# A change to a kernel

A Trainium2 kernel in Tile for eight cores. Each change is traced through the code before it is run; then its result is given, and at the end why.

## The inputs

From the reference program:

~~~python
D_MODEL = 2048
BATCH = 1
SEQ = 256
DEPTH = 2
CHUNK = 64
N_MIXERS = 2
N_GDN_LAYERS = (DEPTH + 1) // 2
N_S5_LAYERS = DEPTH // 2
GDN_K_HEADS = 16
GDN_V_HEADS = 32
GDN_HEAD_K = 128
GDN_HEAD_V = 128
GDN_CONV = 4
GDN_KEY_DIM = GDN_K_HEADS * GDN_HEAD_K
GDN_VAL_DIM = GDN_V_HEADS * GDN_HEAD_V
GDN_CONV_DIM = 2 * GDN_KEY_DIM + GDN_VAL_DIM
GDN_PROJ_DIM = GDN_CONV_DIM + GDN_VAL_DIM + 2 * GDN_V_HEADS
S5_GROUP_CH = 16
S5_GROUPS = D_MODEL // S5_GROUP_CH
S5_STATE = 64
FF_DIM = 4 * D_MODEL
PLE_DIM = 256
NORM_EPS = 1e-6
L2_EPS = 1e-6
kernel_name = 'hybrid_gdn_s5_stream_encoder'
~~~

The reference program's inputs, by name, type and shape, before any split over the cores:

~~~text
x: bfloat16 [1, 256, 2048]
p: bfloat16 [2, 1, 256, 256]
norm_mix: bfloat16 [2, 2048]
norm_mlp: bfloat16 [2, 2048]
norm_ple: bfloat16 [2, 2048]
norm_final: bfloat16 [2048]
gdn_w_in: bfloat16 [1, 2048, 12352]
gdn_conv_w: bfloat16 [1, 4, 8192]
gdn_a_log: bfloat16 [1, 32]
gdn_dt_bias: bfloat16 [1, 32]
gdn_o_norm: bfloat16 [1, 128]
gdn_w_out: bfloat16 [1, 4096, 2048]
s5_w_in: bfloat16 [1, 2048, 2048]
s5_lam_re: bfloat16 [1, 128, 64]
s5_lam_im: bfloat16 [1, 128, 64]
s5_log_step: bfloat16 [1, 128]
s5_b_re: bfloat16 [1, 128, 64, 16]
s5_b_im: bfloat16 [1, 128, 64, 16]
s5_c_re: bfloat16 [1, 128, 16, 64]
s5_c_im: bfloat16 [1, 128, 16, 64]
s5_d: bfloat16 [1, 2048]
s5_w_out: bfloat16 [1, 2048, 4096]
mlp_w_up: bfloat16 [2, 2048, 8192]
mlp_w_down: bfloat16 [2, 8192, 2048]
ple_w_proj: bfloat16 [2, 256, 2048]
ple_w_gate: bfloat16 [2, 2048, 2048]
~~~

## The kernel

This version passes the check below. Parts that the changes do not touch are left out, as marked.

~~~python
import math
import concourse.bass as bass
from concourse import mybir
AF = mybir.ActivationFunctionType
ALU = mybir.AluOpType
BF = mybir.dt.bfloat16
F32 = mybir.dt.float32
I32 = mybir.dt.int32
PSUM = bass.MemoryType.PSUM
G8 = [list(range(8))]
MESH = ("core_a", "core_b", "hbm")
P = 128
D = 2048
EPS = 1e-6
# ... lines 15 to 36 left out
def bc(ap, axis, n):
    a = ap.unsqueeze(axis)
    shape = list(a.shape)
    shape[axis] = n
    return a.to_broadcast(shape)
def kernel(tc, ins, outs):
    nc = tc.nc
    V, A, T, PL, SY = nc.vector, nc.scalar, nc.tensor, nc.gpsimd, nc.sync
    out = outs[0]
    pid = SY.partition_id()
    pa = A.partition_id()
    from contextlib import ExitStack
    with ExitStack() as es:
        cp = es.enter_context(tc.tile_pool(name="const", bufs=1))
        wp = es.enter_context(tc.tile_pool(name="wts", bufs=1))
        ges = ExitStack()
        banks = {"m": ges.enter_context(tc.tile_pool(name="pm", bufs=3, space=PSUM)),
                 "g": ges.enter_context(tc.tile_pool(name="pg", bufs=5, space=PSUM))}
        def mmbank(h=None):
            p = banks["m"] if h is None else banks["m"][h]
            return p.tile([P, 512], F32, name="mmb", tag="mm")
        def gbank(dtype=F32, h=None):
            p = banks["g"] if h is None else banks["g"][h]
            return p.tile([P, 512 if dtype == F32 else 1024], dtype, name="gb", tag="g")
        ap_ = ges.enter_context(tc.tile_pool(name="gdn", bufs=1))
        pools = {"tmp": ges.enter_context(tc.tile_pool(name="gtmp", bufs=2))}
        def tmp(shape, dtype, tag, bufs=None):
            return pools["tmp"].tile(shape, dtype, name=tag, tag=tag, bufs=bufs)
        def ftmp(shape, nm):
            return tmp(shape, F32, "f", 3) if math.prod(shape) > 128 * 256 else tmp(shape, F32, "e", 4)
        wba_all = ap_.tile([P, 16, 64], BF, name="wba_all")
        cdiag = ap_.tile([P, 32, P], BF, name="cdiag")
        pre = ap_.tile([P, 8, 260], BF, name="pre")
        bb = ap_.tile([P, 2, 16, 16], F32, name="bb")
        Cc = ap_.tile([P, 2, 16, 16], F32, name="Cc")
        brow = ap_.tile([P, 2, 16, 16], BF, name="brow")
        crw = ap_.tile([P, 2, 2, 2, 64], BF, name="crw")
        lamr = ap_.tile([16, 2, 2, 64], BF, name="lamr")
        lsb = ap_.tile([P, 16], BF, name="lsb")
        ALs = ap_.tile([P, 2, 4, 4, P], BF, name="ALs")
# ... lines 77 to 80 left out
        wkq = wp.tile([P, 8320], BF, name="wkq", tag="w01")
        w_in = [wkq[:, 0:4096].rearrange("p (k c) -> p k c", k=16), wkq[:, 4096:8192].rearrange("p (k c) -> p k c", k=16)]
        for i in range(2, 6):
            wv = wp.tile([P, 16, 256], BF, name=f"wv{i}", tag=f"w{i}")
            w_in.append(wv[:])
        wsrc = ins["gdn_w_in"][0].rearrange("(k p) c -> p k c", p=P)
        SY.dma_start(out=w_in[0], in_=wsrc[:, :, bass.ds(pid * 256 + 2048, 256)])
        SY.dma_start(out=w_in[1], in_=wsrc[:, :, bass.ds(pid * 256, 256)])
        SY.dma_start(out=wba_all[:], in_=wsrc[:, :, 12288:12352])
        for i in range(2):
            SY.dma_start(out=w_in[2 + i],
                         in_=wsrc[:, :, bass.ds(pid * 512 + 4096 + i * 256, 256)])
        for i in range(2):
            SY.dma_start(out=w_in[4 + i],
# ... lines 95 to 106 stand in the diff
        for i, nm in enumerate(("s5_lam_re", "s5_lam_im")):
# ... lines 108 to 113 stand in the diff
        PL.affine_select(out=identf[:], in_=identf[:], pattern=[[-1, P]], compare_op=ALU.not_equal,
                         fill=1.0, base=0, channel_multiplier=1)
        ident = cp.tile([P, P], BF, name="ident")
        V.tensor_copy(ident[:], identf[:])
        ones = cp.tile([P, P], BF, name="ones")
        V.memset(ones[:], 1.0)
        onesf = ap_.tile([P, P], F32, name="onesf")
        V.memset(onesf[:], 1.0)
        Uf = cp.tile([P, P], F32, name="Uf")
        PL.affine_select(out=Uf[:], in_=onesf[:], pattern=[[1, P]], compare_op=ALU.is_ge,
                         fill=0.0, base=0, channel_multiplier=-1)
        lowc = ap_.tile([P, P], BF, name="lowc")
        PL.affine_select(out=lowc[:], in_=ones[:], pattern=[[-1, P]], compare_op=ALU.is_ge,
                         fill=0.0, base=0, channel_multiplier=1)
        lows = ap_.tile([P, P], BF, name="lows")
        PL.affine_select(out=lows[:], in_=ones[:], pattern=[[-1, P]], compare_op=ALU.is_gt,
                         fill=0.0, base=0, channel_multiplier=1)
        def blockmask(dst, bs, src):
            nb = P // bs
            PL.affine_select(out=dst, in_=src, pattern=[[-bs, nb], [0, bs]], compare_op=ALU.is_ge,
                             fill=0.0, base=0, channel_multiplier=1)
            PL.affine_select(out=dst, in_=dst, pattern=[[bs, nb], [0, bs]], compare_op=ALU.is_ge,
                             fill=0.0, base=bs - 1, channel_multiplier=-1)
        msk = ap_.tile([P, 4, P], BF, name="msk")
        for i, bs in enumerate((16, 32, 64)):
            blockmask(msk[:, i, :], bs, lows[:])
        mL = ap_.tile([P, 4, P], BF, name="mL")
        V.tensor_copy(mL[:, 0, :], msk[:, 0, :])
        V.tensor_tensor(out=mL[:, 1, :], in0=msk[:, 1, :], in1=msk[:, 0, :], op=ALU.subtract)
        V.tensor_tensor(out=mL[:, 2, :], in0=msk[:, 2, :], in1=msk[:, 1, :], op=ALU.subtract)
# ... lines 144 to 154 stand in the diff
        g_fin = cst2[:, 8:10]
        d_col = cst2[:, 10:12]
        g_mix1 = cst2[:, 12:14]
        def rsqrt(dst, src, n, tag):
            y = tmp([P, n], F32, tag + "y", 3)
            V.tensor_scalar(out=y[:].bitcast(I32), in0=src.bitcast(I32), scalar1=-0.5,
                            scalar2=float(0x5F3759DF), op0=ALU.mult, op1=ALU.add)
            xh = tmp([P, n], F32, tag + "x")
            V.tensor_scalar(out=xh[:], in0=src, scalar1=-0.5, scalar2=None, op0=ALU.mult)
            for it in range(3):
                a = tmp([P, n], F32, tag + "a")
                V.tensor_tensor(out=a[:], in0=y[:], in1=y[:], op=ALU.mult)
                V.tensor_tensor(out=a[:], in0=a[:], in1=xh[:], op=ALU.mult)
                y2 = dst if it == 2 else tmp([P, n], F32, tag + "y", 3)[:]
                V.scalar_tensor_tensor(out=y2, in0=a[:], scalar=1.5, in1=y[:], op0=ALU.add, op1=ALU.mult)
                if it < 2:
                    class _Y:
                        def __init__(s, v): s.v = v
                        def __getitem__(s, k): return s.v
                    y = _Y(y2)
        def rowb(col, ps_slice):
            T.matmul(ps_slice, lhsT=col.to_broadcast([P, P]), rhs=identf[:], start=True, stop=True)
        xT = wp.tile([P, 16, 256], BF, name="xT", tag="oB1")
        for h in range(2):
            for q in range(2):
                pt = gbank(BF)
                for k in range(8):
                    T.transpose(pt[:, k * P:(k + 1) * P], xs[:, h, (q * 8 + k) * P:(q * 8 + k + 1) * P], ident[:])
                V.tensor_tensor(out=xT[:, q * 8:(q + 1) * 8, h * P:(h + 1) * P],
                                in0=pt[:].rearrange("p (k t) -> p k t", k=8),
                                in1=bc(g_mix0[:, q * 8:(q + 1) * 8], 2, P), op=ALU.mult)
        xss = ap_.tile([P, 2, 2], F32, name="xss")
        for h in range(2):
            for q in range(2):
                junk = tmp([P, 1024], BF, "t2k", 4)
                A.activation(junk[:], xs[:, h, q * 1024:(q + 1) * 1024], AF.Square, accum_out=xss[:, h, q:q + 1])
        xms = ap_.tile([P, 2], F32, name="xms")
        V.tensor_tensor(out=xms[:], in0=xss[:, :, 0], in1=xss[:, :, 1], op=ALU.add)
        V.tensor_scalar(out=xms[:], in0=xms[:], scalar1=1.0 / D, scalar2=EPS, op0=ALU.mult, op1=ALU.add)
        r0 = ap_.tile([P, 2], F32, name="r0")
        rsqrt(r0[:], xms[:], 2, "r0")
        r0row = ap_.tile([P, 256], F32, name="r0row")
        pr = gbank()
# ... lines 198 to 488 stand in the diff
        def s5t(shape, nm, dtype=F32):
            return ap_.tile(shape, dtype, name=nm)
        lam = s5t([P, 2, 16], "lam")
        pl_ = gbank(BF)
        for i in range(2):
            T.transpose(pl_[:, i * 16:(i + 1) * 16], lamr[:, i, :, :].rearrange("p a b -> p (a b)"), ident[0:16, 0:16])
        V.tensor_copy(lam[:].rearrange("p a b -> p (a b)"), pl_[:, 0:32])
        lre, lim = lam[:, 0, :], lam[:, 1, :]
        stp = s5t([P, 16], "stp")
        A.activation(stp[:], lsb[:], AF.Exp)
        ar = s5t([P, 16], "ar")
        ai = s5t([P, 16], "ai")
        V.tensor_tensor(out=ar[:], in0=lre, in1=stp[:], op=ALU.mult)
        V.tensor_tensor(out=ai[:], in0=lim, in1=stp[:], op=ALU.mult)
# ... lines 503 to 508 left out
        V.tensor_scalar(out=kk_[:], in0=ai[:], scalar1=1.0 / (2 * math.pi), scalar2=MAGIC, op0=ALU.mult, op1=ALU.add)
        V.tensor_scalar(out=kk_[:], in0=kk_[:], scalar1=-MAGIC, scalar2=None, op0=ALU.add)
        red = s5t([P, 16], "red")
        V.scalar_tensor_tensor(out=red[:], in0=kk_[:], scalar=-6.28125, in1=ai[:], op0=ALU.mult, op1=ALU.add)
        V.scalar_tensor_tensor(out=red[:], in0=kk_[:], scalar=-(2 * math.pi - 6.28125), in1=red[:], op0=ALU.mult,
                               op1=ALU.add)
        V.tensor_scalar(out=red[:], in0=red[:], scalar1=-3.1415925, scalar2=3.1415925, op0=ALU.max, op1=ALU.min)
# ... lines 516 to 519 left out
        V.tensor_tensor(out=sh[:], in0=sh[:], in1=sh[:], op=ALU.mult)
        V.tensor_scalar(out=u1[:, 0, :], in0=sh[:], scalar1=-2.0, scalar2=1.0, op0=ALU.mult, op1=ALU.add)
# ... lines 522 to 543 left out
        V.tensor_tensor(out=den[:], in0=lre, in1=lre, op=ALU.mult)
        V.tensor_tensor(out=t_[:], in0=lim, in1=lim, op=ALU.mult)
        V.tensor_tensor(out=den[:], in0=den[:], in1=t_[:], op=ALU.add)
        V.reciprocal(den[:], den[:])
        il = s5t([P, 2, 16], "il")
        V.tensor_tensor(out=il[:, 0, :], in0=lre, in1=den[:], op=ALU.mult)
        V.scalar_tensor_tensor(out=il[:, 1, :], in0=lim, scalar=-1.0, in1=den[:], op0=ALU.mult, op1=ALU.mult)
        nre = s5t([P, 16], "nre")
        V.tensor_scalar(out=nre[:], in0=L[:, 0, :, 1], scalar1=-1.0, scalar2=None, op0=ALU.add)
# ... lines 553 to 580 left out
        cmul(u2[:, 0, :], u2[:, 1, :], (u1[:, 0, :], u1[:, 1, :]), (u1[:, 0, :], u1[:, 1, :]), [P, 16], PL, "u2")
        cmul(u4[:, 0, 0, :], u4[:, 1, 0, :], (u2[:, 0, :], u2[:, 1, :]), (u2[:, 0, :], u2[:, 1, :]), [P, 16], PL, "u4")
        PL.memset(cosT[:, :, 0:1], 1.0)
        PL.memset(sinT[:, :, 0:1], 0.0)
        for k in range(6):
            n = 1 << k
            ub = (bc(u4[:, 0, k, :], 2, n), bc(u4[:, 1, k, :], 2, n))
            cmul(cosT[:, :, n:2 * n], sinT[:, :, n:2 * n], (cosT[:, :, 0:n], sinT[:, :, 0:n]), ub, [P, 16, n], PL,
                 f"ph{k}")
            if k < 5:
                cmul(u4[:, 0, k + 1, :], u4[:, 1, k + 1, :], (u4[:, 0, k, :], u4[:, 1, k, :]),
# ... lines 592 to 597 stand in the diff
        hT = []
        pt = gbank(BF)
        for h in range(2):
            for j in range(2):
                T.transpose(pt[:, (h * 2 + j) * P:(h * 2 + j + 1) * P], xsl[:, h, j * P:(j + 1) * P], ident[:])
        for h in range(2):
            t = cp.tile([P, 2, P], F32, name=f"hT{h}", tag=f"hT{h}", bufs=2)
            V.tensor_copy(t[:], pt[:, h * 256:(h + 1) * 256].rearrange("p (j t) -> p j t", j=2))
            hT.append(t)
        for h in range(2):
            S = st[h]
            pv_ = gbank(BF)
            for hd in range(4):
# ... lines 611 to 616 left out
        def gdn_out(h, pO):
            sq = tmp([P, 4, P], BF, "sq")
# ... lines 619 to 646 left out
        for kh in range(2):
# ... lines 648 to 650 left out
        for hd in range(4):
# ... lines 652 to 657 left out
        for hd in range(4):
# ... lines 659 to 664 left out
        def sumsq(h, pl):
            sq = tmp([P, 2, P], BF, f"q{h}", 4)
# ... lines 667 to 672 left out
        def send_h(h, g):
            pl = tmp([P, 258], BF, f"q{h}", 4)
# ... lines 675 to 699 left out
        def stage_wout(h):
            ps = mmbank(h)
# ... lines 702 to 708 left out
        def stage_mlp(h, rc, up, dn):
            act = ap_.tile([P, 8, P], BF, name=f"act{h}", tag=f"act{h}")
            for grp in range(2):
                ps = mmbank(h)
# ... lines 713 to 725 left out
            for dg in range(4):
                ps = mmbank(h)
# ... lines 728 to 736 left out
        def stage_red(h, rs, r2row):
            ps = mmbank(h)
# ... lines 739 to 746 left out
        def prep_ple(l, pw, pl):
            pt = gbank(BF, 0)
# ... lines 749 to 753 left out
            ps = mmbank(0)
# ... lines 755 to 761 left out
        def stage_gate(h, rc, gw, pp):
            rr = norm_row(h, rc)
            ps = mmbank(h)
# ... lines 765 to 779 left out
        lp = es.enter_context(tc.tile_pool(name="late", bufs=1, reuse_waits="tile"))
        ap_ = lp
        pools["tmp"] = es.enter_context(tc.tile_pool(name="ltmp", bufs=2, reuse_waits="tile"))
# ... lines 783 to 789 left out
        SY.dma_start(out=s5wi[:], in_=ins["s5_w_in"][0].rearrange("(k p) c -> p k c", p=P))
# ... lines 791 to 795 left out
        def stage_s5(h, rc):
            rr = norm_row(h, rc)
            ps = mmbank(h)
# ... lines 799 to 807 left out
            for j in range(2):
                for g in range(8):
                    c0 = (j * 8 + g) * 32
# ... lines 811 to 857 left out
            pl = tmp([P, 256], BF, f"q{h}", 4)
# ... lines 859 to 862 left out
        def stage_s5out(h, rg):
            ps = mmbank(h)
# ... lines 865 to 912 left out
        PL.affine_select(out=mask8[:], in_=ones[:, 0:8], pattern=[[-16, 8]], compare_op=ALU.is_ge, fill=0.0, base=0,
                         channel_multiplier=1)
        PL.affine_select(out=mask8[:], in_=mask8[:], pattern=[[16, 8]], compare_op=ALU.is_ge, fill=0.0, base=15,
                         channel_multiplier=-1)
# ... lines 917 to 937 left out
        PL.affine_select(out=Jm[:], in_=Jm[:], pattern=[[-1, P]], compare_op=ALU.not_equal, fill=1.0, base=-64,
                         channel_multiplier=1)
        PL.affine_select(out=Jm[:], in_=Jm[:], pattern=[[-1, P]], compare_op=ALU.not_equal, fill=-1.0, base=64,
                         channel_multiplier=1)
# ... lines 942 to 964 left out
~~~

## The check

Each version is built for the chip and then run in the instruction-level simulator with its race detector on. The run must end, and the outputs must be finite and agree with the reference within bounds. A version can fail by a data race, a semaphore race, a deadlock, NaN or inf, wrong values, a read of memory that it has not written, or a refusal by the build. The simulator fills memory that was never written with NaN and refuses most reads of bytes that still belong to an earlier tile. Tile gives a tile its slot at its first write; tiles of one tag take their slots in the order in which the code first writes them, while other ready work may be reordered; a deadlock over slots is found when the kernel is built.

## Change 1, to the kernel above

~~~diff
--- before.py
+++ after.py
@@ -95,12 +95,13 @@
                          in_=wsrc[:, :, bass.ds(pid * 512 + 8192 + i * 256, 256)])
         xsl = ap_.tile([P, 2, 256], BF, name="xsl")
         crow = ap_.tile([64, P], BF, name="crow")
-        A.dma_start(out=crow[0:16, :], in_=ins["norm_mix"][0].rearrange("(k p) -> k p", p=P))
+        crow0 = ap_.tile([16, P], BF, name="crow0")
+        A.dma_start(out=crow0[:], in_=ins["norm_mix"][0].rearrange("(k p) -> k p", p=P))
         conv = ins["gdn_conv_w"][0]
-        for r0_, J, base, mul in ((17, 2, 2048, 256), (25, 2, 0, 256), (33, 4, 4096, 512)):
-            for j in range(J):
-                A.dma_start(out=crow[r0_ + 4 * j:r0_ + 4 * j + 4, :], in_=conv[:, bass.ds(pa * mul + base + j * P, P)])
-        A.dma_start(out=crow[16:17, :], in_=ins["gdn_o_norm"][:, :])
+        for r0_, J, base, mul in ((0, 2, 2048, 256), (8, 2, 0, 256), (16, 4, 4096, 512)):
+            A.dma_start(out=crow[r0_:r0_ + 4 * J, :].rearrange("(t j) p -> t j p", t=4),
+                        in_=conv[:, bass.ds(pa * mul + base, J * P)].rearrange("t (j p) -> t j p", p=P))
+        A.dma_start(out=crow[32:33, :], in_=ins["gdn_o_norm"][:, :])
         alog = cp.tile([P, 2, 4], BF, name="alog")
         A.dma_start(out=alog[:, 0, :], in_=ins["gdn_a_log"][0].partition_broadcast(P))
         A.dma_start(out=alog[:, 1, :], in_=ins["gdn_dt_bias"][0].partition_broadcast(P))
@@ -108,6 +109,12 @@
             for u in range(2):
                 PL.dma_start(out=lamr[:, i, u, :], in_=ins[nm][0])
         PL.dma_start(out=lsb[:], in_=ins["s5_log_step"][0].partition_broadcast(P))
+        for i, nm in enumerate(("s5_b_re", "s5_b_im")):
+            for u in range(2):
+                PL.dma_start(out=brow[u * 64:(u + 1) * 64, i, :, :], in_=ins[nm][0].rearrange("g p c -> p g c"))
+        for i, nm in enumerate(("s5_c_re", "s5_c_im")):
+            for u in range(2):
+                PL.dma_start(out=crw[:, i, :, u, :], in_=ins[nm][0].rearrange("(j g) c p -> (g c) j p", j=2))
         crow2 = ap_.tile([16, P], BF, name="crow2")
         identf = cp.tile([P, P], F32, name="identf")
         PL.memset(identf[:], 0.0)
@@ -144,11 +151,11 @@
         V.tensor_tensor(out=mL[:, 3, :], in0=lows[:], in1=msk[:, 2, :], op=ALU.subtract)
         cst = cp.tile([P, 64], F32, name="cst")
         pst = gbank(BF)
-        T.transpose(pst[:, 0:49], crow[0:49, :], ident[0:49, 0:49])
-        V.tensor_copy(cst[:, 0:49], pst[:, 0:49])
+        T.transpose(pst[:, 0:16], crow0[:], ident[0:16, 0:16])
+        V.tensor_copy(cst[:, 0:16], pst[:, 0:16])
         g_mix0 = cst[:, 0:16]
-        o_col = cst[:, 16:17]
-        cvw = cst[:, 17:49]
+        cvw = cst[:, 16:48]
+        o_col = cst[:, 48:49]
         cst2 = cp.tile([P, 14], F32, name="cst2")
         g_mlp = [cst2[:, 0:2], cst2[:, 2:4]]
         g_ple = [cst2[:, 4:6], cst2[:, 6:8]]
@@ -198,291 +205,14 @@
         for h in range(2):
             rowb(r0[:, h:h + 1], pr[:, h * P:(h + 1) * P])
         V.tensor_copy(r0row[:], pr[:, 0:256])
-        for i in range(16):
-            V.tensor_scalar(out=cdiag[:, i, :], in0=ident[:], scalar1=cvw[:, i:i + 1], scalar2=None, op0=ALU.mult)
-        for i in range(16, 32):
-            PL.tensor_scalar(out=cdiag[:, i, :], in0=ident[:], scalar1=cvw[:, i:i + 1], scalar2=None, op0=ALU.mult)
-        V.memset(pre[:, :, 0:4], 0.0)
-        qkv = ap_.tile([P, 8, 256], BF, name="qkv")
-        zs = ap_.tile([P, 4, 256], BF, name="zs")
-        def proj(pair, ps):
-            for t in range(2):
-                for k in range(16):
-                    T.matmul(ps[:, t * 256:(t + 1) * 256], lhsT=w_in[pair][:, k, t * P:(t + 1) * P], rhs=xT[:, k, :],
-                             start=(k == 0), stop=(k == 15))
-        r0b = bc(r0row[:], 1, 2)
-        def project(pair):
-            ps = mmbank()
-            proj(pair, ps)
-            ps3 = ps[:].rearrange("p (t n) -> p t n", t=2)
-            if pair < 4:
-                V.tensor_tensor(out=pre[:, pair * 2:pair * 2 + 2, 4:260], in0=ps3, in1=r0b, op=ALU.mult)
-                pc = mmbank()
-                for t in range(2):
-                    ti = pair * 2 + t
-                    for tap in range(4):
-                        T.matmul(pc[:, t * 256:(t + 1) * 256], lhsT=cdiag[:, ti * 4 + tap, :],
-                                 rhs=pre[:, ti, 1 + tap:257 + tap], start=(tap == 0), stop=(tap == 3))
-                th = tmp([P, 512], F32, "t2k", 4)
-                A.activation(th[:], pc[:], AF.Tanh, scale=0.5)
-                V.scalar_tensor_tensor(out=qkv[:, pair * 2:pair * 2 + 2, :].rearrange("p a b -> p (a b)"),
-                                       in0=th[:], scalar=1.0, in1=pc[:], op0=ALU.add, op1=ALU.mult)
-            else:
-                zr = tmp([P, 512], F32, "t2k", 4)
-                V.tensor_tensor(out=zr[:].rearrange("p (t n) -> p t n", t=2), in0=ps3, in1=r0b, op=ALU.mult)
-                th = tmp([P, 512], F32, "t2k", 4)
-                A.activation(th[:], zr[:], AF.Tanh, scale=0.5)
-                zt = tmp([P, 512], F32, "t2k", 4)
-                V.scalar_tensor_tensor(out=zt[:], in0=th[:], scalar=1.0, in1=zr[:], op0=ALU.add, op1=ALU.mult)
-                V.tensor_scalar(out=zs[:, (pair - 4) * 2:(pair - 4) * 2 + 2, :].rearrange("p a b -> p (a b)"),
-                                in0=zt[:], scalar1=o_col[:, 0:1], scalar2=0.5, op0=ALU.mult, op1=ALU.mult)
-        for pair in range(2):
-            project(pair)
-        wba = ap_.tile([P, 16, 8], BF, name="wba")
-        pv = V.partition_id()
-        V.tensor_copy(wba[:, :, 0:4], wba_all[:, :, bass.ds(pv * 4, 4)])
-        V.tensor_copy(wba[:, :, 4:8], wba_all[:, :, bass.ds(pv * 4 + 32, 4)])
-        pba = gbank()
-        for h in range(2):
-            for k in range(16):
-                T.matmul(pba[:, h * 8:(h + 1) * 8], lhsT=xT[:, k, h * P:(h + 1) * P], rhs=wba[:, k, :],
-                         start=(k == 0), stop=(k == 15))
-        ba = ap_.tile([P, 2, 8], F32, name="ba")
-        for h in range(2):
-            V.tensor_scalar(out=ba[:, h, :], in0=pba[:, h * 8:(h + 1) * 8], scalar1=r0[:, h:h + 1], scalar2=None,
-                            op0=ALU.mult)
-        beta = ap_.tile([P, 2, 4], F32, name="beta")
-        A.activation(beta[:], ba[:, :, 0:4], AF.Tanh, scale=0.5)
-        V.tensor_scalar(out=beta[:], in0=beta[:], scalar1=0.5, scalar2=0.5, op0=ALU.mult, op1=ALU.add)
-        nbeta = ap_.tile([P, 2, 4], F32, name="nbeta")
-        V.tensor_scalar(out=nbeta[:], in0=beta[:], scalar1=-1.0, scalar2=None, op0=ALU.mult)
-        hbeta = ap_.tile([P, 2, 4], F32, name="hbeta")
-        V.tensor_scalar(out=hbeta[:], in0=beta[:], scalar1=0.5, scalar2=None, op0=ALU.mult)
-        gg = ap_.tile([P, 2, 4], F32, name="gg")
-        sa = ap_.tile([P, 2, 4], F32, name="sa")
-        sb_ = ap_.tile([P, 2, 4], F32, name="sb_")
-        V.tensor_tensor(out=sa[:], in0=ba[:, :, 4:8], in1=bc(alog[:, 1, :], 1, 2), op=ALU.add)
-        V.tensor_scalar(out=sb_[:], in0=sa[:], scalar1=-1.0, scalar2=None, op0=ALU.mult)
-        V.tensor_tensor(out=sb_[:], in0=sb_[:], in1=sa[:], op=ALU.min)
-        ea = ap_.tile([P, 4], F32, name="ea")
-        A.activation(ea[:], alog[:, 0, :], AF.Exp)
-        A.activation(sb_[:], sb_[:], AF.Exp)
-        A.activation(sb_[:], sb_[:], AF.Ln, bias=1.0)
-        V.scalar_tensor_tensor(out=sa[:], in0=sa[:], scalar=0.0, in1=sb_[:], op0=ALU.max, op1=ALU.add)
-        V.scalar_tensor_tensor(out=gg[:], in0=sa[:], scalar=-1.0, in1=bc(ea[:], 1, 2), op0=ALU.mult, op1=ALU.mult)
-        def allgather(o, i, h):
-            with tc.collective(replica_groups=G8, shared_outs=[o], sems=1, stream=f"s{h}") as cc:
-                (recv,) = cc.sems
-                inc = cc.remote_dma_broadcast_einops(o, i, remote_sem=recv, repeat="R p f -> S p R f")
-                cc.wait_inc(recv, inc, acquire=[o])
-        def alltoall(o, i, h):
-            with tc.collective(replica_groups=G8, shared_outs=[o], sems=1, stream=f"s{h}") as cc:
-                (recv,) = cc.sems
-                inc = cc.remote_dma_broadcast_einops(o, i, remote_sem=recv, rearrange="R p S f -> S p R f")
-                cc.wait_inc(recv, inc, acquire=[o])
-        kq = qkv[:, 0:4, :]
-        rkq = ap_.tile([P, 2, 4], F32, name="rkq")
-        pss = gbank()
-        for h in range(2):
-            sq = tmp([P, 4, P], BF, "sq")
-            A.activation(sq[:], kq[:, :, h * P:(h + 1) * P], AF.Square, scale=0.5)
-            for t in range(4):
-                T.matmul(pss[:, h * 4 + t:h * 4 + t + 1], lhsT=sq[:, t, :], rhs=ones[:, 0:1], start=True, stop=True)
-        sse = ap_.tile([P, 8], F32, name="sse")
-        V.tensor_scalar(out=sse[:], in0=pss[:, 0:8], scalar1=EPS, scalar2=None, op0=ALU.add)
-        rsqrt(rkq[:].rearrange("p a b -> p (a b)"), sse[:], 8, "rk")
-        V.tensor_scalar(out=rkq[:, :, 0:2], in0=rkq[:, :, 0:2], scalar1=0.5, scalar2=None, op0=ALU.mult)
-        V.tensor_scalar(out=rkq[:, :, 2:4], in0=rkq[:, :, 2:4], scalar1=0.5 * 128 ** -0.5, scalar2=None, op0=ALU.mult)
-        pgc = gbank()
-        for h in range(2):
-            T.matmul(pgc[:, h * 4:h * 4 + 4], lhsT=Uf[:], rhs=gg[:, h, :], start=True, stop=True)
-        gc = ap_.tile([P, 2, 4], F32, name="gc")
-        V.tensor_copy(gc[:].rearrange("p a b -> p (a b)"), pgc[:, 0:8])
-        nbeg = ap_.tile([P, 4], F32, name="nbeg")
-        A.activation(nbeg[:], gc[:, 1, :], AF.Exp)
-        V.tensor_tensor(out=nbeg[:], in0=nbeg[:], in1=nbeta[:, 1, :], op=ALU.mult)
-        st = [dict(), dict()]
-        for h in range(2):
-            S = st[h]
-            tsl = slice(h * P, (h + 1) * P)
-            prr = gbank()
-            for t in range(4):
-                rowb(rkq[:, h, t:t + 1], prr[:, t * P:(t + 1) * P])
-            kqn = ap_.tile([P, 4, P], BF, name=f"kqn{h}")
-            V.tensor_tensor(out=kqn[:], in0=prr[:].rearrange("p (t n) -> p t n", t=4), in1=kq[:, :, tsl], op=ALU.mult)
-            S["kqn"] = kqn
-            pR = gbank()
-            for hd in range(4):
-                T.matmul(pR[:, hd * P:(hd + 1) * P], lhsT=gg[:, h, hd:hd + 1].to_broadcast([P, P]), rhs=Uf[:],
-                         start=True, stop=True)
-            dec = tmp([P, 4, P], F32, "t2k", 4)
-            for hd in range(4):
-                V.tensor_scalar(out=dec[:, hd, :], in0=pR[:, hd * P:(hd + 1) * P], scalar1=gc[:, h, hd:hd + 1],
-                                scalar2=0.0, op0=ALU.subtract, op1=ALU.max)
-            if h == 1:
-                egr = ap_.tile([P, 4, P], BF, name="egr")
-                A.activation(egr[:], pR[:].rearrange("p (a b) -> p a b", a=4), AF.Exp)
-            else:
-                dl = ap_.tile([P, 4], F32, name="dl")
-                V.tensor_tensor(out=dl[:], in0=pR[:, 127:512:128], in1=gc[:, 0, :], op=ALU.subtract)
-                A.activation(dl[:], dl[:], AF.Exp)
-            decb = tmp([P, 4, P], BF, "decb")
-            A.activation(decb[:], dec[:], AF.Exp, scale=-1.0)
-            pkk = gbank()
-            for kh in range(2):
-                T.matmul(pkk[:, kh * P:(kh + 1) * P], lhsT=kqn[:, kh, :], rhs=kqn[:, kh, :], start=True, stop=True)
-            for kh in range(2):
-                T.matmul(pkk[:, (2 + kh) * P:(3 + kh) * P], lhsT=kqn[:, 2 + kh, :], rhs=kqn[:, kh, :],
-                         start=True, stop=True)
-            An = tmp([P, 4, P], BF, "An")
-            for hd in range(4):
-                V.scalar_tensor_tensor(out=An[:, hd, :], in0=pkk[:, (hd // 2) * P:(hd // 2 + 1) * P],
-                                       scalar=nbeta[:, h, hd:hd + 1], in1=decb[:, hd, :], op0=ALU.mult, op1=ALU.mult)
-            QK = tmp([P, 4, P], BF, "QK")
-            for kh in range(2):
-                V.tensor_tensor(out=QK[:, 2 * kh:2 * kh + 2, :],
-                                in0=bc(pkk[:, (2 + kh) * P:(3 + kh) * P], 1, 2),
-                                in1=decb[:, 2 * kh:2 * kh + 2, :], op=ALU.mult)
-            PL.tensor_tensor(out=QK[:], in0=QK[:], in1=bc(lowc[:], 1, 4), op=ALU.mult)
-            lev = []
-            for i in range(4):
-                AL = ALs[:, h, i, :, :]
-                eng = PL if i >= 2 else V
-                eng.tensor_tensor(out=AL, in0=An[:], in1=bc(mL[:, i, :], 1, 4), op=ALU.mult)
-                lev.append(AL)
-            S["lev"] = lev
-            pq = gbank(BF)
-            for hd in range(4):
-                T.transpose(pq[:, hd * P:(hd + 1) * P], QK[:, hd, :], ident[:])
-            QKT = ap_.tile([P, 4, P], BF, name=f"QKT{h}")
-            A.activation(QKT[:].rearrange("p a b -> p (a b)"), pq[:, 0:512], AF.Copy)
-            S["QKT"] = QKT
-            Mt = lev[0]
-            pt = gbank(BF)
-            for hd in range(4):
-                T.transpose(pt[:, hd * P:(hd + 1) * P], Mt[:, hd, :], ident[:])
-            M1 = ap_.tile([P, 4, P], BF, name=f"M1_{h}")
-            A.activation(M1[:].rearrange("p a b -> p (a b)"), pt[:, 0:512], AF.Copy)
-            S["M"], S["Mt"] = M1, Mt
-            if h == 0:
-                pkt = gbank(BF)
-                for kh in range(2):
-                    T.transpose(pkt[:, kh * P:(kh + 1) * P], kqn[:, kh, :], ident[:])
-                kd = ap_.tile([P, 4, P], BF, name="kd")
-                for hd in range(4):
-                    V.tensor_scalar(out=kd[:, hd, :], in0=pkt[:, (hd // 2) * P:(hd // 2 + 1) * P],
-                                    scalar1=dl[:, hd:hd + 1], scalar2=None, op0=ALU.mult)
-            else:
-                qg = ap_.tile([P, 4, P], BF, name="qg")
-                for kh in range(2):
-                    V.tensor_tensor(out=qg[:, 2 * kh:2 * kh + 2, :], in0=bc(kqn[:, 2 + kh, :], 1, 2),
-                                    in1=egr[:, 2 * kh:2 * kh + 2, :], op=ALU.mult)
-        def mm4(lhs, rhs, both=None):
-            ps = gbank()
-            for hd in range(4):
-                T.matmul(ps[:, hd * P:(hd + 1) * P], lhsT=lhs[:, hd, :], rhs=rhs[:, hd, :], start=True, stop=True)
-            return ps[:].rearrange("p (a b) -> p a b", a=4)
-        identb = bc(ident[:], 1, 4)
-        scr = wp.tile([P, 8320], BF, name="scr", tag="w01")
-        scr_n = [0]
-        def newt(nm):
-            if scr_n[0] < 16:
-                scr_n[0] += 1
-                o = (scr_n[0] - 1) * 512
-                return scr[:, o:o + 512].rearrange("p (a b) -> p a b", a=4)
-            return tmp([P, 4, P], BF, "nw", 10)
-        for h in range(2):
-            S = st[h]
-            IM = newt("IM"); V.tensor_tensor(out=IM[:], in0=S["M"][:], in1=identb, op=ALU.add)
-            S["IM"] = IM
-        for h in range(2):
-            S = st[h]
-            p1 = mm4(S["Mt"], S["M"])
-            M2 = newt("M2"); V.tensor_copy(M2[:], p1)
-            p2 = mm4(S["M"], S["Mt"])
-            M2t = newt("M2t"); A.activation(M2t[:], p2, AF.Copy)
-            I2t = newt("I2t"); V.tensor_tensor(out=I2t[:], in0=M2t[:], in1=identb, op=ALU.add)
-            S["M2"], S["M2t"], S["I2t"] = M2, M2t, I2t
-        for h in range(2):
-            S = st[h]
-            p2 = mm4(S["M2"], S["M2t"])
-            M4t = newt("M4t"); A.activation(M4t[:], p2, AF.Copy)
-            p1 = mm4(S["M2t"], S["M2"])
-            M4 = newt("M4"); A.activation(M4[:], p1, AF.Copy)
-            I4t = newt("I4t"); V.tensor_tensor(out=I4t[:], in0=M4t[:], in1=identb, op=ALU.add)
-            py = mm4(S["I2t"], S["IM"])
-            Y1 = newt("Y1"); A.activation(Y1[:], py, AF.Copy)
-            S["M4"], S["M4t"], S["I4t"], S["Y1"] = M4, M4t, I4t, Y1
-        for h in range(2):
-            S = st[h]
-            p2 = mm4(S["M4"], S["M4t"])
-            I8t = newt("I8t"); V.tensor_tensor(out=I8t[:], in0=p2, in1=identb, op=ALU.add)
-            py = mm4(S["I4t"], S["Y1"])
-            Y2 = newt("Y2"); A.activation(Y2[:], py, AF.Copy)
-            S["I8t"], S["Y2"] = I8t, Y2
-        for h in range(2):
-            S = st[h]
-            p1 = mm4(S["I8t"], S["Y2"])
-            X = newt("X0"); A.activation(X[:], p1, AF.Copy)
-            p2 = mm4(S["Y2"], S["I8t"])
-            Xt = newt("Xt0"); A.activation(Xt[:], p2, AF.Copy)
-            S["X"], S["Xt"] = X, Xt
-        for lv in range(1, 4):
-            for h in range(2):
-                S = st[h]
-                pw_ = mm4(S["lev"][lv], S["X"])
-                W = newt("W"); A.activation(W[:], pw_, AF.Copy)
-                S["W"] = W
-            for h in range(2):
-                S = st[h]
-                p1 = mm4(S["Xt"], S["W"])
-                X = newt(f"X{lv}"); V.tensor_tensor(out=X[:], in0=p1, in1=S["X"][:], op=ALU.add)
-                if lv < 3:
-                    p2 = mm4(S["W"], S["Xt"])
-                    Xt = newt(f"Xt{lv}")
-                    V.tensor_tensor(out=Xt[:], in0=p2, in1=S["Xt"][:], op=ALU.add)
-                    S["Xt"] = Xt
-                S["X"] = X
-        for pair in range(2, 6):
-            project(pair)
-        w_out = wp.tile([P, 32, 256], BF, name="w_out", tag="wO")
-        osrc = ins["gdn_w_out"][0].rearrange("(k p) c -> p k c", p=P)
-        for i in range(2):
-            SY.dma_start(out=w_out[:, i * 16:(i + 1) * 16, :], in_=osrc[:, i * 16:(i + 1) * 16, :])
-        def load_mlp(l):
-            up = [wp.tile([P, 16, 256], BF, name=f"up{l}_{q}", tag=f"w{2 + q}") for q in range(4)]
-            us = ins["mlp_w_up"][l].rearrange("(k p) c -> p k c", p=P)
-            for q in range(4):
-                SY.dma_start(out=up[q][:], in_=us[:, :, q * 256:(q + 1) * 256])
-            return up
-        def load_down(l):
-            dn = [lp.tile([P, 8, 512], BF, name=f"dn{l}_{q}", tag=f"wD{q}") for q in range(4)]
-            ds_ = ins["mlp_w_down"][l].rearrange("(k p) c -> p k c", p=P)
-            for q in range(4):
-                SY.dma_start(out=dn[q][:], in_=ds_[:, :, q * 512:(q + 1) * 512])
-            return dn
-        def load_gate(l):
-            gw = lp.tile([P, 16, 256], BF, name=f"gw{l}", tag="wG")
-            SY.dma_start(out=gw[:], in_=ins["ple_w_gate"][l].rearrange("(k p) c -> p k c", p=P))
-            pw = lp.tile([P, 2, 256], BF, name=f"pw{l}", tag="wP")
-            SY.dma_start(out=pw[:], in_=ins["ple_w_proj"][l].rearrange("(k p) c -> p k c", p=P))
-            pl = lp.tile([P, 2, 256], BF, name=f"pl{l}", tag="pP")
-            SY.dma_start(out=pl[:], in_=ins["p"][l][0].rearrange("(h p) d -> p h d", p=P))
-            return gw, pw, pl
-        up0 = load_mlp(0)
-        for i, nm in enumerate(("s5_b_re", "s5_b_im")):
-            for u in range(2):
-                A.dma_start(out=brow[u * 64:(u + 1) * 64, i, :, :], in_=ins[nm][0].rearrange("g p c -> p g c"))
-        for i, nm in enumerate(("s5_c_re", "s5_c_im")):
-            for u in range(2):
-                A.dma_start(out=crw[:, i, :, u, :], in_=ins[nm][0].rearrange("(j g) c p -> (g c) j p", j=2))
-        A.dma_start(out=xsl[:], in_=ins["x"][0].rearrange("(h p) d -> p h d", p=P)[:, :, bass.ds(pa * 256, 256)])
-        A.dma_start(out=crow2[0:4, :], in_=ins["norm_mlp"].rearrange("l (j p) -> (l j) p", p=P))
-        A.dma_start(out=crow2[4:8, :], in_=ins["norm_ple"].rearrange("l (j p) -> (l j) p", p=P))
-        A.dma_start(out=crow2[8:10, :], in_=ins["norm_final"].rearrange("(j p) -> j p", p=P))
-        A.dma_start(out=crow2[10:12, :], in_=ins["s5_d"].rearrange("l (j p) -> (l j) p", p=P))
-        A.dma_start(out=crow2[12:14, :],
-                    in_=ins["norm_mix"][1, bass.ds(pa * 256, 256)].rearrange("(j p) -> j p", p=P))
+        pst2 = gbank(BF)
+        T.transpose(pst2[:, 0:33], crow[0:33, :], ident[0:33, 0:33])
+        V.tensor_copy(cst[:, 16:49], pst2[:, 0:33])
+        for i in range(32):
+            ti, tap = i // 4, i % 4
+            col = tap * 2 + ti if ti < 2 else 8 + tap * 2 + ti - 2 if ti < 4 else 16 + tap * 4 + ti - 4
+            (V if i < 16 else PL).tensor_scalar(out=cdiag[:, i, :], in0=ident[:], scalar1=cvw[:, col:col + 1],
+                                                scalar2=None, op0=ALU.mult)
         cosT = cp.tile([P, 16, 64], F32, name="cosT")
         sinT = cp.tile([P, 16, 64], F32, name="sinT")
         rhoT = cp.tile([P, 16, 32], F32, name="rhoT")
@@ -592,6 +322,281 @@
                      (u4[:, 0, k, :], u4[:, 1, k, :]), [P, 16], PL, f"u4{k}")
         V.tensor_copy(rhoT[:], bc(rho[:], 2, 32))
         V.memset(rhoT[:, :, 0:1], 0.0)
+        V.memset(pre[:, :, 0:4], 0.0)
+        qkv = ap_.tile([P, 8, 256], BF, name="qkv")
+        zs = ap_.tile([P, 4, 256], BF, name="zs")
+        def proj(pair, ps):
+            for t in range(2):
+                for k in range(16):
+                    T.matmul(ps[:, t * 256:(t + 1) * 256], lhsT=w_in[pair][:, k, t * P:(t + 1) * P], rhs=xT[:, k, :],
+                             start=(k == 0), stop=(k == 15))
+        r0b = bc(r0row[:], 1, 2)
+        def project(pair):
+            ps = mmbank()
+            proj(pair, ps)
+            ps3 = ps[:].rearrange("p (t n) -> p t n", t=2)
+            if pair < 4:
+                V.tensor_tensor(out=pre[:, pair * 2:pair * 2 + 2, 4:260], in0=ps3, in1=r0b, op=ALU.mult)
+                pc = mmbank()
+                for t in range(2):
+                    ti = pair * 2 + t
+                    for tap in range(4):
+                        T.matmul(pc[:, t * 256:(t + 1) * 256], lhsT=cdiag[:, ti * 4 + tap, :],
+                                 rhs=pre[:, ti, 1 + tap:257 + tap], start=(tap == 0), stop=(tap == 3))
+                th = tmp([P, 512], F32, "t2k", 4)
+                A.activation(th[:], pc[:], AF.Tanh, scale=0.5)
+                V.scalar_tensor_tensor(out=qkv[:, pair * 2:pair * 2 + 2, :].rearrange("p a b -> p (a b)"),
+                                       in0=th[:], scalar=1.0, in1=pc[:], op0=ALU.add, op1=ALU.mult)
+            else:
+                zr = tmp([P, 512], F32, "t2k", 4)
+                V.tensor_tensor(out=zr[:].rearrange("p (t n) -> p t n", t=2), in0=ps3, in1=r0b, op=ALU.mult)
+                th = tmp([P, 512], F32, "t2k", 4)
+                A.activation(th[:], zr[:], AF.Tanh, scale=0.5)
+                zt = tmp([P, 512], F32, "t2k", 4)
+                V.scalar_tensor_tensor(out=zt[:], in0=th[:], scalar=1.0, in1=zr[:], op0=ALU.add, op1=ALU.mult)
+                V.tensor_scalar(out=zs[:, (pair - 4) * 2:(pair - 4) * 2 + 2, :].rearrange("p a b -> p (a b)"),
+                                in0=zt[:], scalar1=o_col[:, 0:1], scalar2=0.5, op0=ALU.mult, op1=ALU.mult)
+        for pair in range(2):
+            project(pair)
+        wba = ap_.tile([P, 16, 8], BF, name="wba")
+        pv = V.partition_id()
+        V.tensor_copy(wba[:, :, 0:4], wba_all[:, :, bass.ds(pv * 4, 4)])
+        V.tensor_copy(wba[:, :, 4:8], wba_all[:, :, bass.ds(pv * 4 + 32, 4)])
+        pba = gbank()
+        for h in range(2):
+            for k in range(16):
+                T.matmul(pba[:, h * 8:(h + 1) * 8], lhsT=xT[:, k, h * P:(h + 1) * P], rhs=wba[:, k, :],
+                         start=(k == 0), stop=(k == 15))
+        ba = ap_.tile([P, 2, 8], F32, name="ba")
+        for h in range(2):
+            V.tensor_scalar(out=ba[:, h, :], in0=pba[:, h * 8:(h + 1) * 8], scalar1=r0[:, h:h + 1], scalar2=None,
+                            op0=ALU.mult)
+        beta = ap_.tile([P, 2, 4], F32, name="beta")
+        A.activation(beta[:], ba[:, :, 0:4], AF.Tanh, scale=0.5)
+        V.tensor_scalar(out=beta[:], in0=beta[:], scalar1=0.5, scalar2=0.5, op0=ALU.mult, op1=ALU.add)
+        nbeta = ap_.tile([P, 2, 4], F32, name="nbeta")
+        V.tensor_scalar(out=nbeta[:], in0=beta[:], scalar1=-1.0, scalar2=None, op0=ALU.mult)
+        hbeta = ap_.tile([P, 2, 4], F32, name="hbeta")
+        V.tensor_scalar(out=hbeta[:], in0=beta[:], scalar1=0.5, scalar2=None, op0=ALU.mult)
+        gg = ap_.tile([P, 2, 4], F32, name="gg")
+        sa = ap_.tile([P, 2, 4], F32, name="sa")
+        sb_ = ap_.tile([P, 2, 4], F32, name="sb_")
+        V.tensor_tensor(out=sa[:], in0=ba[:, :, 4:8], in1=bc(alog[:, 1, :], 1, 2), op=ALU.add)
+        V.tensor_scalar(out=sb_[:], in0=sa[:], scalar1=-1.0, scalar2=None, op0=ALU.mult)
+        V.tensor_tensor(out=sb_[:], in0=sb_[:], in1=sa[:], op=ALU.min)
+        ea = ap_.tile([P, 4], F32, name="ea")
+        A.activation(ea[:], alog[:, 0, :], AF.Exp)
+        A.activation(sb_[:], sb_[:], AF.Exp)
+        A.activation(sb_[:], sb_[:], AF.Ln, bias=1.0)
+        V.scalar_tensor_tensor(out=sa[:], in0=sa[:], scalar=0.0, in1=sb_[:], op0=ALU.max, op1=ALU.add)
+        V.scalar_tensor_tensor(out=gg[:], in0=sa[:], scalar=-1.0, in1=bc(ea[:], 1, 2), op0=ALU.mult, op1=ALU.mult)
+        def allgather(o, i, h):
+            with tc.collective(replica_groups=G8, shared_outs=[o], sems=1, stream=f"s{h}") as cc:
+                (recv,) = cc.sems
+                inc = cc.remote_dma_broadcast_einops(o, i, remote_sem=recv, repeat="R p f -> S p R f")
+                cc.wait_inc(recv, inc, acquire=[o])
+        def alltoall(o, i, h):
+            with tc.collective(replica_groups=G8, shared_outs=[o], sems=1, stream=f"s{h}") as cc:
+                (recv,) = cc.sems
+                inc = cc.remote_dma_broadcast_einops(o, i, remote_sem=recv, rearrange="R p S f -> S p R f")
+                cc.wait_inc(recv, inc, acquire=[o])
+        kq = qkv[:, 0:4, :]
+        rkq = ap_.tile([P, 2, 4], F32, name="rkq")
+        pss = gbank()
+        for h in range(2):
+            sq = tmp([P, 4, P], BF, "sq")
+            A.activation(sq[:], kq[:, :, h * P:(h + 1) * P], AF.Square, scale=0.5)
+            for t in range(4):
+                T.matmul(pss[:, h * 4 + t:h * 4 + t + 1], lhsT=sq[:, t, :], rhs=ones[:, 0:1], start=True, stop=True)
+        sse = ap_.tile([P, 8], F32, name="sse")
+        V.tensor_scalar(out=sse[:], in0=pss[:, 0:8], scalar1=EPS, scalar2=None, op0=ALU.add)
+        rsqrt(rkq[:].rearrange("p a b -> p (a b)"), sse[:], 8, "rk")
+        V.tensor_scalar(out=rkq[:, :, 0:2], in0=rkq[:, :, 0:2], scalar1=0.5, scalar2=None, op0=ALU.mult)
+        V.tensor_scalar(out=rkq[:, :, 2:4], in0=rkq[:, :, 2:4], scalar1=0.5 * 128 ** -0.5, scalar2=None, op0=ALU.mult)
+        pgc = gbank()
+        for h in range(2):
+            T.matmul(pgc[:, h * 4:h * 4 + 4], lhsT=Uf[:], rhs=gg[:, h, :], start=True, stop=True)
+        gc = ap_.tile([P, 2, 4], F32, name="gc")
+        V.tensor_copy(gc[:].rearrange("p a b -> p (a b)"), pgc[:, 0:8])
+        nbeg = ap_.tile([P, 4], F32, name="nbeg")
+        A.activation(nbeg[:], gc[:, 1, :], AF.Exp)
+        V.tensor_tensor(out=nbeg[:], in0=nbeg[:], in1=nbeta[:, 1, :], op=ALU.mult)
+        st = [dict(), dict()]
+        for h in range(2):
+            S = st[h]
+            tsl = slice(h * P, (h + 1) * P)
+            prr = gbank()
+            for t in range(4):
+                rowb(rkq[:, h, t:t + 1], prr[:, t * P:(t + 1) * P])
+            kqn = ap_.tile([P, 4, P], BF, name=f"kqn{h}")
+            V.tensor_tensor(out=kqn[:], in0=prr[:].rearrange("p (t n) -> p t n", t=4), in1=kq[:, :, tsl], op=ALU.mult)
+            S["kqn"] = kqn
+            pR = gbank()
+            for hd in range(4):
+                T.matmul(pR[:, hd * P:(hd + 1) * P], lhsT=gg[:, h, hd:hd + 1].to_broadcast([P, P]), rhs=Uf[:],
+                         start=True, stop=True)
+            dec = tmp([P, 4, P], F32, "t2k", 4)
+            for hd in range(4):
+                V.tensor_scalar(out=dec[:, hd, :], in0=pR[:, hd * P:(hd + 1) * P], scalar1=gc[:, h, hd:hd + 1],
+                                scalar2=0.0, op0=ALU.subtract, op1=ALU.max)
+            if h == 1:
+                egr = ap_.tile([P, 4, P], BF, name="egr")
+                A.activation(egr[:], pR[:].rearrange("p (a b) -> p a b", a=4), AF.Exp)
+            else:
+                dl = ap_.tile([P, 4], F32, name="dl")
+                V.tensor_tensor(out=dl[:], in0=pR[:, 127:512:128], in1=gc[:, 0, :], op=ALU.subtract)
+                A.activation(dl[:], dl[:], AF.Exp)
+            decb = tmp([P, 4, P], BF, "decb")
+            A.activation(decb[:], dec[:], AF.Exp, scale=-1.0)
+            pkk = gbank()
+            for kh in range(2):
+                T.matmul(pkk[:, kh * P:(kh + 1) * P], lhsT=kqn[:, kh, :], rhs=kqn[:, kh, :], start=True, stop=True)
+            for kh in range(2):
+                T.matmul(pkk[:, (2 + kh) * P:(3 + kh) * P], lhsT=kqn[:, 2 + kh, :], rhs=kqn[:, kh, :],
+                         start=True, stop=True)
+            An = tmp([P, 4, P], BF, "An")
+            for hd in range(4):
+                V.scalar_tensor_tensor(out=An[:, hd, :], in0=pkk[:, (hd // 2) * P:(hd // 2 + 1) * P],
+                                       scalar=nbeta[:, h, hd:hd + 1], in1=decb[:, hd, :], op0=ALU.mult, op1=ALU.mult)
+            QK = tmp([P, 4, P], BF, "QK")
+            for kh in range(2):
+                V.tensor_tensor(out=QK[:, 2 * kh:2 * kh + 2, :],
+                                in0=bc(pkk[:, (2 + kh) * P:(3 + kh) * P], 1, 2),
+                                in1=decb[:, 2 * kh:2 * kh + 2, :], op=ALU.mult)
+            PL.tensor_tensor(out=QK[:], in0=QK[:], in1=bc(lowc[:], 1, 4), op=ALU.mult)
+            lev = []
+            for i in range(4):
+                AL = ALs[:, h, i, :, :]
+                eng = PL if i >= 2 else V
+                eng.tensor_tensor(out=AL, in0=An[:], in1=bc(mL[:, i, :], 1, 4), op=ALU.mult)
+                lev.append(AL)
+            S["lev"] = lev
+            pq = gbank(BF)
+            for hd in range(4):
+                T.transpose(pq[:, hd * P:(hd + 1) * P], QK[:, hd, :], ident[:])
+            QKT = ap_.tile([P, 4, P], BF, name=f"QKT{h}")
+            A.activation(QKT[:].rearrange("p a b -> p (a b)"), pq[:, 0:512], AF.Copy)
+            S["QKT"] = QKT
+            Mt = lev[0]
+            pt = gbank(BF)
+            for hd in range(4):
+                T.transpose(pt[:, hd * P:(hd + 1) * P], Mt[:, hd, :], ident[:])
+            M1 = ap_.tile([P, 4, P], BF, name=f"M1_{h}")
+            A.activation(M1[:].rearrange("p a b -> p (a b)"), pt[:, 0:512], AF.Copy)
+            S["M"], S["Mt"] = M1, Mt
+            if h == 0:
+                pkt = gbank(BF)
+                for kh in range(2):
+                    T.transpose(pkt[:, kh * P:(kh + 1) * P], kqn[:, kh, :], ident[:])
+                kd = ap_.tile([P, 4, P], BF, name="kd")
+                for hd in range(4):
+                    V.tensor_scalar(out=kd[:, hd, :], in0=pkt[:, (hd // 2) * P:(hd // 2 + 1) * P],
+                                    scalar1=dl[:, hd:hd + 1], scalar2=None, op0=ALU.mult)
+            else:
+                qg = ap_.tile([P, 4, P], BF, name="qg")
+                for kh in range(2):
+                    V.tensor_tensor(out=qg[:, 2 * kh:2 * kh + 2, :], in0=bc(kqn[:, 2 + kh, :], 1, 2),
+                                    in1=egr[:, 2 * kh:2 * kh + 2, :], op=ALU.mult)
+        def mm4(lhs, rhs, both=None):
+            ps = gbank()
+            for hd in range(4):
+                T.matmul(ps[:, hd * P:(hd + 1) * P], lhsT=lhs[:, hd, :], rhs=rhs[:, hd, :], start=True, stop=True)
+            return ps[:].rearrange("p (a b) -> p a b", a=4)
+        identb = bc(ident[:], 1, 4)
+        scr = wp.tile([P, 8320], BF, name="scr", tag="w01")
+        scr_n = [0]
+        def newt(nm):
+            if scr_n[0] < 16:
+                scr_n[0] += 1
+                o = (scr_n[0] - 1) * 512
+                return scr[:, o:o + 512].rearrange("p (a b) -> p a b", a=4)
+            return tmp([P, 4, P], BF, "nw", 10)
+        for h in range(2):
+            S = st[h]
+            IM = newt("IM"); V.tensor_tensor(out=IM[:], in0=S["M"][:], in1=identb, op=ALU.add)
+            S["IM"] = IM
+        for h in range(2):
+            S = st[h]
+            p1 = mm4(S["Mt"], S["M"])
+            M2 = newt("M2"); V.tensor_copy(M2[:], p1)
+            p2 = mm4(S["M"], S["Mt"])
+            M2t = newt("M2t"); A.activation(M2t[:], p2, AF.Copy)
+            I2t = newt("I2t"); V.tensor_tensor(out=I2t[:], in0=M2t[:], in1=identb, op=ALU.add)
+            S["M2"], S["M2t"], S["I2t"] = M2, M2t, I2t
+        for h in range(2):
+            S = st[h]
+            p2 = mm4(S["M2"], S["M2t"])
+            M4t = newt("M4t"); A.activation(M4t[:], p2, AF.Copy)
+            p1 = mm4(S["M2t"], S["M2"])
+            M4 = newt("M4"); A.activation(M4[:], p1, AF.Copy)
+            I4t = newt("I4t"); V.tensor_tensor(out=I4t[:], in0=M4t[:], in1=identb, op=ALU.add)
+            py = mm4(S["I2t"], S["IM"])
+            Y1 = newt("Y1"); A.activation(Y1[:], py, AF.Copy)
+            S["M4"], S["M4t"], S["I4t"], S["Y1"] = M4, M4t, I4t, Y1
+        for h in range(2):
+            S = st[h]
+            p2 = mm4(S["M4"], S["M4t"])
+            I8t = newt("I8t"); V.tensor_tensor(out=I8t[:], in0=p2, in1=identb, op=ALU.add)
+            py = mm4(S["I4t"], S["Y1"])
+            Y2 = newt("Y2"); A.activation(Y2[:], py, AF.Copy)
+            S["I8t"], S["Y2"] = I8t, Y2
+        for h in range(2):
+            S = st[h]
+            p1 = mm4(S["I8t"], S["Y2"])
+            X = newt("X0"); A.activation(X[:], p1, AF.Copy)
+            p2 = mm4(S["Y2"], S["I8t"])
+            Xt = newt("Xt0"); A.activation(Xt[:], p2, AF.Copy)
+            S["X"], S["Xt"] = X, Xt
+        for lv in range(1, 4):
+            for h in range(2):
+                S = st[h]
+                pw_ = mm4(S["lev"][lv], S["X"])
+                W = newt("W"); A.activation(W[:], pw_, AF.Copy)
+                S["W"] = W
+            for h in range(2):
+                S = st[h]
+                p1 = mm4(S["Xt"], S["W"])
+                X = newt(f"X{lv}"); V.tensor_tensor(out=X[:], in0=p1, in1=S["X"][:], op=ALU.add)
+                if lv < 3:
+                    p2 = mm4(S["W"], S["Xt"])
+                    Xt = newt(f"Xt{lv}")
+                    V.tensor_tensor(out=Xt[:], in0=p2, in1=S["Xt"][:], op=ALU.add)
+                    S["Xt"] = Xt
+                S["X"] = X
+        for pair in range(2, 6):
+            project(pair)
+        w_out = wp.tile([P, 32, 256], BF, name="w_out", tag="wO")
+        osrc = ins["gdn_w_out"][0].rearrange("(k p) c -> p k c", p=P)
+        for i in range(2):
+            SY.dma_start(out=w_out[:, i * 16:(i + 1) * 16, :], in_=osrc[:, i * 16:(i + 1) * 16, :])
+        def load_mlp(l):
+            up = [wp.tile([P, 16, 256], BF, name=f"up{l}_{q}", tag=f"w{2 + q}") for q in range(4)]
+            us = ins["mlp_w_up"][l].rearrange("(k p) c -> p k c", p=P)
+            for q in range(4):
+                SY.dma_start(out=up[q][:], in_=us[:, :, q * 256:(q + 1) * 256])
+            return up
+        def load_down(l):
+            dn = [lp.tile([P, 8, 512], BF, name=f"dn{l}_{q}", tag=f"wD{q}") for q in range(4)]
+            ds_ = ins["mlp_w_down"][l].rearrange("(k p) c -> p k c", p=P)
+            for q in range(4):
+                SY.dma_start(out=dn[q][:], in_=ds_[:, :, q * 512:(q + 1) * 512])
+            return dn
+        def load_gate(l):
+            gw = lp.tile([P, 16, 256], BF, name=f"gw{l}", tag="wG")
+            SY.dma_start(out=gw[:], in_=ins["ple_w_gate"][l].rearrange("(k p) c -> p k c", p=P))
+            pw = lp.tile([P, 2, 256], BF, name=f"pw{l}", tag="wP")
+            SY.dma_start(out=pw[:], in_=ins["ple_w_proj"][l].rearrange("(k p) c -> p k c", p=P))
+            pl = lp.tile([P, 2, 256], BF, name=f"pl{l}", tag="pP")
+            SY.dma_start(out=pl[:], in_=ins["p"][l][0].rearrange("(h p) d -> p h d", p=P))
+            return gw, pw, pl
+        SY.dma_start(out=xsl[:], in_=ins["x"][0].rearrange("(h p) d -> p h d", p=P)[:, :, bass.ds(pid * 256, 256)])
+        SY.dma_start(out=crow2[0:4, :], in_=ins["norm_mlp"].rearrange("l (j p) -> (l j) p", p=P))
+        SY.dma_start(out=crow2[4:8, :], in_=ins["norm_ple"].rearrange("l (j p) -> (l j) p", p=P))
+        SY.dma_start(out=crow2[8:10, :], in_=ins["norm_final"].rearrange("(j p) -> j p", p=P))
+        SY.dma_start(out=crow2[10:12, :], in_=ins["s5_d"].rearrange("l (j p) -> (l j) p", p=P))
+        SY.dma_start(out=crow2[12:14, :],
+                    in_=ins["norm_mix"][1, bass.ds(pid * 256, 256)].rearrange("(j p) -> j p", p=P))
+        up0 = load_mlp(0)
         pc2 = gbank(BF)
         T.transpose(pc2[:, 0:14], crow2[0:14, :], ident[0:14, 0:14])
         V.tensor_copy(cst2[:], pc2[:, 0:14])
~~~

### Trace

1. The hunks in order.
 - Hunk 1: `crow0` [16, P] is new and takes the `norm_mix` rows. The conv rows of `crow` move to 0..31 and `gdn_o_norm` to row 32. Eight conv DMAs become three.
 - Hunk 2: the `brow` and `crw` loads move from the ACT queue to the Pool queue, and earlier.
 - Hunk 3: `pst` transposes only `crow0`. `cvw` becomes `cst[:, 16:48]` and `o_col` becomes `cst[:, 48:49]`.
 - Hunk 4: the projection and GDN block leaves this place. `pst2` and a remapped `cdiag` loop come in, and the S5 table code follows.
 - Hunk 5: the removed block returns after `rhoT`. The `xsl` and `crow2` loads now go on SP with `pid`, before `up0`.

2. Row arithmetic. The new view `"(t j) p -> t j p", t=4` makes row r0_ + t·J + j.
 - Group 0 (r0_=0, J=2) fills rows 0..7, group 1 (8, J=2) rows 8..15, and group 2 (16, J=4) rows 16..31. Row 32 is `gdn_o_norm`.
 - `crow[0:33, :]` is therefore fully named, with no gap.
 - `V.tensor_copy(cst[:, 16:49], pst2[:, 0:33])` puts row r in column 16 + r. `cvw` is rows 0..31 and `o_col` is 16 + 32 = 48, which matches.

3. Column map in the `cdiag` loop.
 - i=0: ti=0, tap=0, col 0. i=5: ti=1, tap=1, col 1·2+1 = 3, which is group 0's t=1, j=1.
 - i=14: ti=3, tap=2, col 8+4+3−2 = 13, which is row 8+2·2+1.
 - i=16: ti=4, tap=0, col 16. i=31: ti=7, tap=3, col 16+12+3 = 31.
 - `project` reads `cdiag[:, ti * 4 + tap, :]`, so the index i = 4·ti + tap is unchanged. The values agree with the old `17 + 4j + t` layout.

4. Source side. `conv[:, bass.ds(pa * mul + base, J * P)]` viewed as `"t (j p) -> t j p"` gives shape [4, J, 128]. The last core, pa=7, group 2, starts at 7·512+4096 = 7680 and ends at 8192, which is GDN_CONV_DIM. It is in bounds, and the shapes match the destination [4, J, 128].

5. Does the destination step partitions in a later dim? Its dims are t with step J rows, j with step one row, and p with step 1.
 - The Trainium skill's DMA page warns that an SBUF-side pattern whose non-leading dim steps whole partitions builds and runs but lands in the wrong bytes, since only dim 0 selects the partition.
 - Read literally, j=1 would run past the 128-element row of `crow` into a neighbour. Rows such as 1, 3 and 5 would stay unwritten, and the transpose of `crow[0:33, :]` would read NaN.

6. Against that, the page's example is `(k p) f -> p k f`, whose two partition dims cannot be merged. Here t steps J rows with j counting J rows of one, so the two dims are exactly one run of 4J consecutive partitions.
 - If the descriptor is formed after merging adjacent dims, dim 0 alone steps the partitions and every byte is right.
 - If the three dims are kept, step 5 applies. The printed lines do not show which, and the skill does not treat a mergeable pair separately.
 - The row order was altered from j-major to t-major, which makes the destination exactly this mergeable run. The question stays open, and it is the main risk.

7. `crow0`. It is written by one ACT DMA over [16, 128], and `T.transpose(pst[:, 0:16], crow0[:], ident[0:16, 0:16])` reads all of it. `g_mix0 = cst[:, 0:16]` is copied from there before the `xT` multiply. The later copy touches columns 16..48 only, so the two writes to `cst` are disjoint.

8. `brow` and `crw` on Pool. The destinations are plain: `brow[u * 64:(u + 1) * 64, i, :, :]` has partitions in dim 0, and `crw[:, i, :, u, :]` is [128, 2, 64].
 - Each `brow` DMA has 64·16 = 1024 runs of 16 elements, 64 per engine over 16 engines. `crw` has 256 runs. The skill limits Pool descriptors by the carveout but gives no count that these exceed.
 - The ACT queue cannot cast, so the source and destination dtypes already matched, and no accumulate is involved. Both tiles are now loaded before the S5 code rather than just ahead of it.

9. PSUM slots. The gbank order is now `pst`, four `pt`, `pr`, `pst2`, `pl_` and the S5 uses, then `pba` onward. `pst2` is read by one copy into `cst`, which depends only on DMAs and the transpose, so its bank comes free. No consumer of an earlier bank waits on a later one: `pr` is drained by `V.tensor_copy(r0row[:], ...)` before `pst2`.

10. Names used by the moved S5 code. The visible lines use `gbank`, `lamr`, `lsb`, `ident`, `u1`, `u4`, `cmul`, `bc` and `MAGIC`, none of them defined in the removed block. `ap_` is still the gdn pool there. Lines 503-508, 516-519, 522-543 and 553-580 are left out; any use in them of `mm4`, `newt` or `st` cannot be seen.

11. Names in the returned block: `r0row`, `r0`, `xT`, `w_in`, `wba_all`, `alog` and the masks are all written above it. `cdiag` is filled before `project(0)`. `V.memset(pre[:, :, 0:4], 0.0)` still precedes the conv reads at `1 + tap`. Pool does the S5 `cmul` chain before the `lowc` multiply of `QK`, which only delays it.

12. SP order. `w_out`, `xsl`, five `crow2` loads, then `up0`.
 - `up` tags w2..w5 wait for the `w_in[2..5]` reads in `project(2..5)`, which need neither `xsl` nor `crow2`. No cycle forms.
 - `xsl` and `crow2` come before that wait, so `pc2` and `hT` get their data.
 - `pid` is SP's own register, matching the issuing engine. `crow2` rows 0..13 are all named (0:4, 4:8, 8:10, 10:12, 12:14), and `cst2` is first written from `pc2` after `rhoT`, as before the change.

13. Slot `w01`. `scr` still comes after `project(0)` and `project(1)` in code order, so `wkq`'s readers are all issued earlier. The `t2k` and `nw` sequences are unchanged inside the block.

14. Weighing. The index remap, the slot orders and the queue moves all close. The riskiest access is the three-dim `crow` destination. If its dims were kept, unwritten rows would reach the transpose as NaN or as an out-of-row access. The dims being one unbroken run, `crow[r0_:r0_ + 4 * J, :]`, favours right placement. The forecast is a pass, held with moderate confidence.

Verdict before the run: it passes the check (chance of passing: 62 in 100).

### Result

The version read memory that it had not written, or went out of bounds.

~~~text
concourse.bass_interp.WorkerFailure: Worker process crashed during simulation: 1 (exit code 1), 2 (exit code 1), 3 (exit code 1), 4 (exit code 1), 5 (exit code 1), 6 (exit code 1), 7 (exit code 1), 8 (exit code 1)
Worker 1 raised ValueError: crow_142: access pattern [[256, 4], [1, 256]] at element offset 0, with 2-byte elements, spans bytes [0, 512) of each partition, counted from the tensor's first byte there, but the tensor's bytes there are [0, 256). On trn2 a run past the end does not wrap into the next partition: it lands on whatever is allocated after the tensor in the same one. Keep the access inside the tensor, or allocate one tensor that covers the whole range
(The other workers' errors are in this exception's `raised`, and on stderr.)
~~~

## Trying a fix

Step 5 found it. On `crow`, group 0's j and p join into the message's [1, 256]: 512 bytes against a 256-byte row; t's step is the 256 in [256, 4]. Each destination must be consecutive rows of 128 elements. One DMA per j supplies that, without a wider tile.

~~~diff
--- before.py
+++ after.py
@@ -100,6 +100,6 @@
         conv = ins["gdn_conv_w"][0]
         for r0_, J, base, mul in ((0, 2, 2048, 256), (8, 2, 0, 256), (16, 4, 4096, 512)):
-            A.dma_start(out=crow[r0_:r0_ + 4 * J, :].rearrange("(t j) p -> t j p", t=4),
-                        in_=conv[:, bass.ds(pa * mul + base, J * P)].rearrange("t (j p) -> t j p", p=P))
+            for j in range(J):
+                A.dma_start(out=crow[r0_ + 4 * j:r0_ + 4 * j + 4, :], in_=conv[:, bass.ds(pa * mul + base + j * P, P)])
         A.dma_start(out=crow[32:33, :], in_=ins["gdn_o_norm"][:, :])
         alog = cp.tile([P, 2, 4], BF, name="alog")
@@ -210,7 +210,5 @@
         V.tensor_copy(cst[:, 16:49], pst2[:, 0:33])
         for i in range(32):
-            ti, tap = i // 4, i % 4
-            col = tap * 2 + ti if ti < 2 else 8 + tap * 2 + ti - 2 if ti < 4 else 16 + tap * 4 + ti - 4
-            (V if i < 16 else PL).tensor_scalar(out=cdiag[:, i, :], in0=ident[:], scalar1=cvw[:, col:col + 1],
+            (V if i < 16 else PL).tensor_scalar(out=cdiag[:, i, :], in0=ident[:], scalar1=cvw[:, i:i + 1],
                                                 scalar2=None, op0=ALU.mult)
         cosT = cp.tile([P, 16, 64], F32, name="cosT")
~~~

Every conv DMA now writes four whole rows, so all three groups stay inside `crow` and fill rows 0 to 31. Row 4·ti + tap equals i, so `cvw[:, i:i + 1]` is the right column, and row 32 still gives column 48. No tile grows. The crash came before anything else was tested: the moved S5 block, its left-out lines and the Pool loads may hide a second fault, which is the remaining risk. Chance of passing: 80 in 100.

The patched version passed the check.

The run confirms that the conv loads, the `cdiag` columns and the moved blocks pass together; the patched version was not run on a chip. The patch cures the fault. It gives up the folding of eight conv DMAs into three, and `crow` is again filled tile by tile, four taps each. The forecast's "The crash came before anything else was tested" is false: the version had been built and failed in simulation. Consecutive rows were also not what was missing, since the failing destination covered consecutive rows too; what each DMA needed was that only its first dim steps partitions. The printed code shows no other place to mend.

## Why change 1 failed

The rule is on the Trainium skill's DMA page: an SBUF-side pattern takes its partition from dim 0 alone, and a run past the end of the row stays in that partition. Before the change, each conv DMA wrote `crow[r0_ + 4 * j:r0_ + 4 * j + 4, :]`, where dim 0 was the one dim that stepped partitions.

A chip would be harmed by the skill's account (not run): in group 0 the second half of each run overwrites whatever follows `crow`, and rows 1, 3, 5 and 7 stay unwritten by this DMA.

The trace in hindsight. Step 6 went wrong. It said that t and j form "exactly one run of 4J consecutive partitions" and that every byte might be right after "merging adjacent dims". That merge was only supposed, and step 14 then leaned on it. The printed shapes offered another: j's step of 128 equals p's count of 128, so j joins p. Left unmerged, j would still be a later dim that steps a row, which the rule cited in step 5 forbids. Step 5 had already reached the result and should have stood.

Step 2's "fully named, with no gap" counts flat rows, so it does not show that those partitions are written; step 3's column map relies on the same rows. Step 5 was only incomplete on order: the simulator stops at the out-of-range DMA itself, before any transpose could read NaN.

To carry over. When several DMAs are folded into one by a rearranged SBUF view, write out [step, count] per dim: if a dim after the first steps a whole row with a count above 1, or the later dims together reach past the row's end, the access runs along the partition and past the tensor, even where the rows are consecutive.
